# A change to a kernel

A Trainium2 kernel in raw Bass. Each change is traced through the code before it is run; then its result is given, and at the end why.

## The inputs

From the reference program:

~~~python
D_MODEL = 1024
BATCH = 1
SEQ = 1024
DEPTH = 1
DEC_BATCH = 8
DEC_SEQ = 4
PAST_LEN = 8192
PAGE_SIZE = 128
GROUP_DIM = 64
W_A = 6 * GROUP_DIM
W_B = 4 * GROUP_DIM
W_C = 6 * GROUP_DIM
D_MIX = W_A + W_B + W_C
D_IN = 2 * W_A + W_B + 3 * W_C
CONV_A_WIDTH = 31
CONV_A_HIST = CONV_A_WIDTH - 1
POOL_WINDOWS = (2, 4, 8, 16)
POOL_GROUP = W_B // len(POOL_WINDOWS)
POOL_HIST = max(POOL_WINDOWS) - 1
CONV_C_WIDTH = 3
CONV_C_HIST = CONV_C_WIDTH - 1
N_EXPERT_GROUPS = 4
EXPERTS_PER_GROUP = 4
N_EXPERTS = N_EXPERT_GROUPS * EXPERTS_PER_GROUP
TOP_K = 2
D_EXPERT = 512
LN_EPS = 1e-5
DEEPNORM_ALPHA = (2 * DEPTH) ** 0.25
DEEPNORM_BETA = (8 * DEPTH) ** -0.25
kernel_name = 'hybrid_conv_pool_shortconv_hiermoe_step'
_drawn_inputs = setup_inputs
def setup_inputs(seed: int = 0) -> dict:
    key = jax.random.key(seed)
    ks = jax.random.split(key, 32)
    f = jnp.float32
    nrm = lambda k, shape, s: jax.random.normal(k, shape, f) * s
    L = DEPTH
    return {
        'x_prompt': nrm(ks[0], (BATCH, SEQ, D_MODEL), 1.0),
        'x_sample': nrm(ks[1], (DEC_BATCH, DEC_SEQ, D_MODEL), 1.0),
        'state_conv_a': nrm(ks[2], (L, DEC_BATCH, CONV_A_HIST, W_A), 0.5),
        'state_pool_b': nrm(ks[3], (L, DEC_BATCH, POOL_HIST, W_B), 1.0),
        'state_conv_c': nrm(ks[4], (L, DEC_BATCH, CONV_C_HIST, W_C), 0.5),
        'w_in': nrm(ks[5], (L, D_MODEL, D_IN), D_MODEL ** -0.5),
        'b_in': nrm(ks[6], (L, D_IN), 0.02),
        'conv_a_w': nrm(ks[7], (L, CONV_A_WIDTH, W_A), CONV_A_WIDTH ** -0.5),
        'conv_a_b': nrm(ks[8], (L, W_A), 0.02),
        'ln_a_g': 1.0 + nrm(ks[9], (L, W_A), 0.02),
        'ln_a_b': nrm(ks[10], (L, W_A), 0.02),
        'w_pool': nrm(ks[11], (L, len(POOL_WINDOWS), POOL_GROUP, POOL_GROUP), POOL_GROUP ** -0.5),
        'pool_scale': 1.0 + nrm(ks[12], (L, W_B), 0.1),
        'conv_c_w': nrm(ks[13], (L, CONV_C_WIDTH, W_C), CONV_C_WIDTH ** -0.5),
        'w_out': nrm(ks[14], (L, D_MIX, D_MODEL), DEEPNORM_BETA * D_MIX ** -0.5),
        'b_out': nrm(ks[15], (L, D_MODEL), 0.02),
        'ln1_g': 1.0 + nrm(ks[16], (L, D_MODEL), 0.02),
        'ln1_b': nrm(ks[17], (L, D_MODEL), 0.02),
        'w_router_group': nrm(ks[18], (L, D_MODEL, N_EXPERT_GROUPS), D_MODEL ** -0.5),
        'b_router_group': nrm(ks[19], (L, N_EXPERT_GROUPS), 0.01),
        'w_router_expert': nrm(ks[20], (L, D_MODEL, N_EXPERTS), D_MODEL ** -0.5),
        'b_router_expert': nrm(ks[21], (L, N_EXPERTS), 0.01),
        'w_gate': nrm(ks[22], (L, N_EXPERTS, D_MODEL, D_EXPERT), D_MODEL ** -0.5),
        'w_up': nrm(ks[23], (L, N_EXPERTS, D_MODEL, D_EXPERT), D_MODEL ** -0.5),
        'w_down': nrm(ks[24], (L, N_EXPERTS, D_EXPERT, D_MODEL), DEEPNORM_BETA * D_EXPERT ** -0.5),
        'ln2_g': 1.0 + nrm(ks[25], (L, D_MODEL), 0.02),
        'ln2_b': nrm(ks[26], (L, D_MODEL), 0.02),
    }
def setup_inputs(seed=0):
    import zlib
    import numpy as np
    out = dict(_drawn_inputs(seed))
    spreads = {}
    factors = {'conv_a_b': 4.577,
     'ln_a_g': 20.035,
     'ln_a_b': 41.254,
     'b_out': 11.719,
     'b_router_group': 22.072,
     'b_router_expert': 20.41,
     'ln2_g': 21.992,
     'ln2_b': 21.958,
     'pool_scale': 3.786,
     'state_conv_c': 2.714}
    for name, (base, spread) in spreads.items():
        noise = np.random.default_rng([zlib.crc32(name.encode()), seed]).standard_normal(out[name].shape)
        drawn = base * np.exp(spread * noise) if base else spread * noise
        out[name] = __import__('jax').numpy.asarray(drawn.astype(out[name].dtype))
    for name, factor in factors.items():
        out[name] = (out[name] * factor).astype(out[name].dtype)
    return out
~~~

## The kernel

This version passes the check below. Parts that the changes do not touch are left out, as marked.

~~~python
from contextlib import ExitStack
import concourse.bass as bass
from concourse import mybir
F32 = mybir.dt.float32
F32R = mybir.dt.float32r
BF16 = mybir.dt.bfloat16
I32 = mybir.dt.int32
U32 = mybir.dt.uint32
ALU = mybir.AluOpType
ACT = mybir.ActivationFunctionType
AX = mybir.AxisListType.X
ds = bass.ds
P = 128
D = 1024
SEQ, DECB, DECT = 1024, 8, 4
NS = DECB * DECT
TOK = SEQ + NS
KD = D // P
NT = (TOK + P - 1) // P
GRP = TOK // 3
LASTP = SEQ - 2 * GRP
WA, WB, WC = 384, 256, 384
CA, CB, CC = WA // P, WB // P, WC // P
D_IN = 2 * WA + WB + 3 * WC
NCH = D_IN // P
TAPS, HA = 31, 30
HB = 15
HC = 2
NG, EPG = 4, 4
NE = NG * EPG
# ... lines 31 to 34 left out
MAXT = (2 * TOK + NE * (P - 1)) // P
NTAB = MAXT + 2
# ... lines 37 to 43 left out
LC, LCS = HC + SEQ, HC + DECT
OFF_B = 2 * 2 * D
OFF_C = OFF_B + CB * (LB + DECB * LBS)
OFF_STAGE = OFF_C + CC * (LC + DECB * LCS)
OFF_BC = 4 * 2 * D
RAWW = OFF_BC + 3 * D
# ... lines 50 to 56 left out
def build(nc, x_prompt, x_sample, st_a, st_b, st_c, w_in, b_in, conv_a_w, conv_a_b, ln_a_g, ln_a_b,
# ... lines 58 to 63 left out
    with ExitStack() as ctx:
# ... lines 65 to 67 left out
        def S(name):
            if name not in sems:
                sems[name] = ctx.enter_context(nc.semaphore(name))
            return sems[name]
# ... lines 72 to 74 left out
        RAW = sb("RAW", [P, RAWW], F32)
        MIX = sb("MIX", [P, KD * TOK], F32)
        F2 = sb("F2", [P, 4 * TOK], F32)
        C = sb("C", [P, 912], F32)
        TRI = sb("TRI", [P, 2, P], BF16)
# ... lines 80 to 89 left out
        pcA, pcB = const(TAPS * CA), const(37)
# ... lines 91 to 96 left out
        COL_CB, COL_G, COL_B, COL_PS, COL_CW = NCH, NCH + 3, NCH + 6, NCH + 9, NCH + 11
# ... lines 98 to 104 left out
        def ext(off, chunks, length, slen):
            a = RAW[:, off:off + chunks * length].rearrange("p (c t) -> p c t", c=chunks)
            o = off + chunks * length
            b = RAW[:, o:o + chunks * DECB * slen].rearrange("p (c b t) -> p c b t", c=chunks, b=DECB)
            return a, b
        aP, aS = ext(0, CA, LA, LAS)
        bP, bS = ext(OFF_B, CB, LB, LBS)
        cP, cS = ext(OFF_C, CC, LC, LCS)
        unit = [RAW[:, u * 2 * D:(u + 1) * 2 * D] if u < 4 else MIX[:, (u - 4) * 2 * D:(u - 3) * 2 * D]
                for u in range(6)]
        bc_g1, bc_b1, bc_bo = (RAW[:, OFF_BC + i * D:OFF_BC + (i + 1) * D] for i in range(3))
        mix = MIX[:, :].rearrange("p (c t) -> p c t", c=KD)
        gs = F2[:, 0:TOK]
        xrow = ([F2[:, 0:D], F2[:, TOK:TOK + D]] + [MIX[:, (2 + i) * D:(3 + i) * D] for i in range(NT - 3)]
                + [RAW[:, OFF_STAGE:OFF_STAGE + D]])
# ... lines 120 to 123 left out
        def mx(n):
            a = moff[0]
            moff[0] += n
            assert moff[0] <= KD * TOK
            return MIX[:, a:a + n]
        def bank(b, n=512, rows=P):
            return PS[0:rows, b, 0:n]
# ... lines 131 to 133 left out
        L = wpool[:, 0:NT * 20].rearrange("p (i c) -> p i c", i=NT)
        bn = [wpool[:, 180 + 18 * q:192 + 18 * q].rearrange("p (h s) -> p h s", h=2) for q in range(2)]
        mv = [wpool[:, 192 + 18 * q:194 + 18 * q] for q in range(2)]
        sd = [wpool[:, 194 + 18 * q:195 + 18 * q] for q in range(2)]
        rstd = [wpool[:, 195 + 18 * q:196 + 18 * q] for q in range(2)]
        nmr = [wpool[:, 196 + 18 * q:197 + 18 * q] for q in range(2)]
        ig = mx(P)
        it = mx(NTAB)
        tokid = mx(NT)
        dsc = mx(EPG)
        iint = mx(P).bitcast(I32)
        g9 = [mx(NT) for _ in range(10)]
        g36 = [mx(NT * NG).rearrange("p (i c) -> p i c", i=NT) for _ in range(8)]
        g144 = [mx(NT * NE).rearrange("p (i g j) -> p i g j", i=NT, g=NG) for _ in range(4)]
        Mb = mx(NT * NE // 2).bitcast(BF16).rearrange("p (i e) -> p i e", i=NT)
        ntf, inc, exc, ci, ci2 = (mx(NE) for _ in range(5))
        r18 = [mx(2 * NT).rearrange("p (k i) -> p k i", k=2) for _ in range(9)]
        wgt = mx(2 * NT).rearrange("p (k i) -> p k i", k=2)
        slot = mx(2 * NT).bitcast(U32).rearrange("p (k i) -> p k i", k=2)
        ohp = RAW[:, OFF_BC:OFF_BC + 2 * NT * P].rearrange("p (k i m) -> p k i m", k=2, i=NT)
        oht = RAW[:, OFF_BC + 2 * NT * P:OFF_BC + 2 * NT * (P + NTAB)].rearrange("p (k i m) -> p k i m", k=2, i=NT)
        table = mx(NTAB).bitcast(U32)
        idxc = mx(1).bitcast(U32)
        carrier = mx(3)
        xg, yrow, hid = F2[:, 0:D], F2[:, TOK:TOK + D], F2[:, 2 * TOK:2 * TOK + F]
        x1c = [RAW[:, i * D:(i + 1) * D] for i in range(8)] + [RAW[:, OFF_BC:OFF_BC + D]]
        bc_g2, bc_b2 = RAW[:, OFF_BC + D:OFF_BC + 2 * D], RAW[:, OFF_BC + 2 * D:OFF_BC + 3 * D]
        yg = [MIX[:, i * D:(i + 1) * D] for i in range(4)] + [F2[:, i * TOK:i * TOK + D] for i in range(4)]
        out_a = RAW[:, OFF_STAGE:OFF_STAGE + 3 * WA].rearrange("p (s n) -> p s n", s=3)
        out_b = RAW[:, OFF_B:OFF_B + 3 * WB].rearrange("p (s n) -> p s n", s=3)
        out_ap, out_c = (RAW[:, OFF_B + 3 * WB + i * WA:OFF_B + 3 * WB + (i + 1) * WA] for i in range(2))
        out_cp = RAW[:, OFF_STAGE + 3 * WA:OFF_STAGE + 4 * WA]
        stdev = [F2[:, 2 * TOK + g * GRP:2 * TOK + (g + 1) * GRP] for g in range(3)]
        wsum_p = [mix[:, 5 + i] for i in range(2)]
        wsum_s = [RAW[:, OFF_STAGE + i * DECB * LBS:OFF_STAGE + (i + 1) * DECB * LBS]
                  .rearrange("p (b t) -> p b t", b=DECB) for i in range(2)]
        prods = [(mix[:, 5 + c], F2[:, TOK:2 * TOK], mix[:, 6 + c] if c < CC - 1 else gs) for c in range(CC)]
        PER_A, PER_B = P // LAS, P // LBS
        squares = F2[:, 3 * TOK:4 * TOK].rearrange("p (c t) -> p c t", c=CA)
# ... lines 173 to 176 left out
        jobs = ([(f"a{j}", "state_out_a", j + 1) for j in range(3)]
# ... lines 178 to 180 left out
                + [(n, "state_out_bc", j + 5) for j, n in enumerate(("c0", "c1"))]
# ... lines 182 to 186 left out
        def taps(eng, c, n, w_of, bias, P_, S_, out, sem, base):
            for j in range(n):
                parts = [(out[:, ds(c, 1), h * 512:(h + 1) * 512],
                          P_[:, ds(c, 1), j + h * 512:j + (h + 1) * 512]) for h in range(2)]
                parts.append((out[:, ds(c, 1), SEQ:].rearrange("p a (b t) -> p (a b) t", b=DECB),
                              S_[:, ds(c, 1), :, j:j + DECT].rearrange("p a b t -> p (a b) t")))
                for h, (o, a) in enumerate(parts):
                    if j == 0 and bias is not None:
                        ins = eng.tensor_scalar(o, a, w_of(j), bias, ALU.mult, ALU.add)
                    elif j == 0:
                        ins = eng.tensor_scalar(o, a, w_of(j), None, ALU.mult)
                    else:
                        eng.wait_ge(sem, base + 3 * (j - 1) + h + 1)
                        ins = eng.scalar_tensor_tensor(o, a, w_of(j), o, ALU.mult, ALU.add)
                    ins.then_inc(sem, 1)
        N_U, N_C, N_BG = 2 * CA, 2 * CA + CB, 2 * CA + CB + 2 * CC
        LO_DVE, LO_POOL = (0, 2, 3, 4), (1, 5)
        def wait_lo(eng, e, u):
            if u in LO_DVE:
                eng.wait_ge(S("unit_lo_dve"), len(LO_DVE) * e + LO_DVE.index(u) + 1)
            else:
                eng.wait_ge(S("unit_lo_pool"), len(LO_POOL) * e + LO_POOL.index(u) + 1)
# ... lines 209 to 238 left out
        def _(sp):
# ... lines 240 to 249 left out
            def win_pair(n, b0, b1):
                for q, b in enumerate((b0, b1)):
                    sp.wait_ge(S("win_lo"), n + q - 1)
# ... lines 253 to 259 left out
            sp.wait_ge(S("win_lo"), N_BG + 1)
# ... lines 261 to 277 left out
            sp.wait_ge(S("conv_taps"), 3 * TAPS * CA)
# ... lines 279 to 285 left out
            sp.wait_ge(S("tap_products"), CC)
# ... lines 287 to 289 left out
            sp.wait_ge(S("win_lo"), NCH)
            sp.wait_ge(S("state_stored_a"), 16 * DECB)
            for dst, src in ((bc_bo, b_out), (bc_g1, ln1_g), (bc_b1, ln1_b)):
                sp.dma_start(dst, src[0:1, :].to_broadcast((P, D))).then_inc(S("ln1_rows"), 16)
# ... lines 294 to 296 left out
            sp.wait_ge(S("short_conv"), 2 * CC)
            load_t(1)
            load_t(2)
            for i in range(NT):
# ... lines 301 to 307 left out
                if i == 0:
                    for u in range(4):
                        sp.wait_ge(S("wo_lo"), u + 1)
# ... lines 311 to 327 left out
            sp.dma_start(bc_g2, ln2_g[0:1, :].to_broadcast((P, D))).then_inc(S("ln2_rows"), 16)
            sp.dma_start(bc_b2, ln2_b[0:1, :].to_broadcast((P, D))).then_inc(S("ln2_rows"), 16)
# ... lines 330 to 335 left out
        def _(pool):
# ... lines 337 to 360 left out
            pool.dma_start(brt[:, 0:NG], b_rg[0:1, :].to_broadcast((P, NG))).then_inc(S("router_in"), 16)
            pool.dma_start(brt[:, NG:], b_re[0:1, :].to_broadcast((P, NE))).then_inc(S("router_in"), 16)
            def win_lo(n, q):
                pool.wait_ge(S("win_hi"), n + 1)
                pool.tensor_tensor(win[:, q, 1], wraw[q].rearrange("p (k m) -> p k m", k=KD),
                                   win[:, q, 0].bitcast(F32), ALU.subtract).then_inc(S("win_lo"), 1)
# ... lines 367 to 374 left out
            win_lo(0, 0)
            win_lo(1, 1)
            with pool.Fori(0, CA) as c:
                win_lo(2 * c + 2, 0)
                gate_mul(c, 2 * c + 2, aP, aS, c, HA)
                win_lo(2 * c + 3, 1)
            sums = Tally(S("window_sums"))
            t, u = wsum_p, wsum_s
            def window_sum(c, i):
                lo, step = 2 ** (i + 1) - 1, 2 ** i
# ... lines 385 to 388 left out
                sums(pool.tensor_tensor(t[i % 2][:, lo:LB], a[:, lo:LB], a[:, lo - step:LB - step], ALU.add))
                sums(pool.tensor_tensor(u[i % 2][:, :, lo:LBS], b[:, :, lo:LBS], b[:, :, lo - step:LBS - step],
                                        ALU.add))
            def minus_token(c):
                pool.wait_ge(sums.sem, sums.n)
                m = mix[:, CA + c]
                for h in range(2):
# ... lines 396 to 398 left out
                    pool.tensor_tensor(m[r, 0:HB + 1], t[h][r, HB:2 * HB + 1], rc[r, c], ALU.mult
# ... lines 400 to 402 left out
                pool.tensor_tensor(m[:, 0:SEQ], m[:, 0:SEQ], bP[:, c, HB:], ALU.subtract).then_inc(S("pooled"), 1)
                ms = m[:, SEQ:].rearrange("p (b t) -> p b t", b=DECB)
                pool.tensor_tensor(ms, ms, bS[:, c, :, HB:], ALU.subtract).then_inc(S("pooled"), 1)
            def short_conv(c):
                o, p1, p2 = prods[c]
                pool.wait_ge(S("tap_products"), c + 1)
                pool.tensor_tensor(o, o, p1, ALU.add).then_inc(S("short_conv"), 1)
                pool.wait_ge(S("short_conv"), 2 * c + 1)
                pool.tensor_tensor(o, o, p2, ALU.add).then_inc(S("short_conv"), 1)
            win_lo(N_U + 2, 0)
# ... lines 413 to 415 left out
            win_lo(N_U + 3, 1)
# ... lines 417 to 420 left out
            win_lo(N_C + 2, 0)
            window_sum(1, 1)
            window_sum(1, 2)
            win_lo(N_C + 3, 1)
            gate_mul(3, N_C + 2, cP, cS, 0, HC)
            window_sum(1, 3)
            win_lo(N_C + 4, 0)
            win_lo(N_C + 5, 1)
            gate_mul(4, N_C + 4, cP, cS, 1, HC)
            minus_token(1)
            win_lo(N_BG, 0)
            short_conv(0)
            win_lo(N_BG + 1, 1)
            gate_mul(5, N_C + 6, cP, cS, 2, HC)
            short_conv(1)
            win_lo(NCH - 1, 0)
# ... lines 437 to 445 left out
            for i in range(NT):
                M = rows_of(i)
                r = trow[(i + 2) % 3][0:M]
                if i + 2 < NT:
                    mix_lo(i + 2)
                pool.wait_ge(S("x1_normed"), i + 1)
                pool.tensor_tensor(r, r, bc_g1[0:M], ALU.mult).then_inc(S("x1_scaled"), 1)
                pool.wait_ge(S("x1_scaled"), i + 1)
                pool.tensor_tensor(r, r, bc_b1[0:M], ALU.add).then_inc(S("x1_ready"), 1)
            own2 = Tally(S("route_consts"))
            pool.wait_ge(S("mix_lo"), NT)
            for dst, n, base, step, mult in ((ig, P, 0, 1, 0), (it, NTAB, 0, 1, 0), (tokid, NT, 0, P, 1),
                                             (dsc, EPG, EPG, -1, 0)):
                own2(pool.iota(dst, [[step, n]], base=base, channel_multiplier=mult,
                               allow_small_or_imprecise_dtypes=True))
            pool.memset(carrier[:, 0:1], 0.0).then_inc(S("y_free"), 1)
            pool.memset(carrier[:, 1:2], 0.0).then_inc(S("y_copied"), 1)
            def gather(t):
                pool.tensor_copy(idxc, table[:, ds(t, 1)]).then_inc(S("index_copied"), 1)
                pool.wait_ge(S("index_copied"), t + 1)
                pool.tensor_tensor(carrier[:, 0:1], epsc, epsc, ALU.add)
                pool.indirect_dma_start(xg, None, x1_dram, bass.IndirectOffsetOnAxis(ap=idxc, axis=0)
                                        ).then_inc(S("rows_in"), 16)
            def lo_unit(e, u):
                h, l = unit_parts(u)
                pool.wait_ge(S("unit_hi"), 6 * e + u + 1)
                pool.tensor_tensor(l, unit_raw(u), h.bitcast(F32), ALU.subtract).then_inc(S("unit_lo_pool"), 1)
            pool.wait_ge(S("table_ready"), 1)
            pool.wait_ge(S("x1_stored"), 16 * NT)
            gather(0)
            for u in LO_POOL:
                lo_unit(0, u)
            pool.wait_ge(S("xe_turned"), 1)
            gather(1)
            def tile(t, e, last):
                if last:
                    lo_unit(e + 1, LO_POOL[0])
                pool.wait_ge(S("xe_turned"), t + 2)
                gather(t + 2)
                pool.wait_ge(S("y_copied"), t + 2)
                pool.dma_start(y_dram[ds(t * P, P), :], yrow).then_inc(S("y_stored"), 16)
                if last:
                    lo_unit(e + 1, LO_POOL[1])
                pool.wait_ge(S("y_stored"), 16 * t + 16)
                pool.tensor_tensor(carrier[:, 1:2], epsc, epsc, ALU.add).then_inc(S("y_free"), 1)
# ... lines 491 to 496 left out
            pool.tensor_tensor(carrier[:, 2:3], epsc, epsc, ALU.add)
# ... lines 498 to 508 left out
            for i in range(NT):
                M = rows_of(i)
                pool.wait_ge(S("out_scaled"), i + 1)
                pool.tensor_tensor(x1c[i][0:M], x1c[i][0:M], bc_b2[0:M], ALU.add).then_inc(S("out_ready"), 1)
# ... lines 513 to 515 left out
        def _(act):
            act.dma_start(vec_rows[0:TAPS * CA, 0, :], conv_a_w[0].rearrange("t (c p) -> (t c) p", p=P)
# ... lines 518 to 524 left out
            act.dma_start(vec_rows[at:at + 3 * CC, 1, :], conv_c_w[0].rearrange("t (c p) -> (t c) p", p=P)
# ... lines 526 to 559 left out
            def to_gs(n, q, col_, func):
                evacuate(n, q, col_, func, lambda a, m: gs[:, a:a + m],
                         gs[:, SEQ:].rearrange("p (b t) -> p b t", b=DECB))
# ... lines 563 to 571 left out
            with act.Fori(1, CA) as c:
# ... lines 573 to 576 left out
            def window_scale(c):
                act.wait_ge(S("window_sums"), 4 if c == 0 else 12)
                m = mix[:, CA + c]
                for h in range(2):
                    r = slice(64 * h, 64 * h + 64)
                    w = winv[r, c:c + 1]
                    act.activation(m[r, HB + 1:SEQ], wsum_p[h][r, 2 * HB + 1:LB], ACT.Copy, scale=w)
                    mm = act.activation(m[r, SEQ:].rearrange("p (b t) -> p b t", b=DECB), wsum_s[h][r, :, HB:],
                                        ACT.Copy, scale=w)
                mm.then_inc(S("window_scaled"), 1)
            def tap_products(c):
                act.wait_ge(S("gate_mul"), 2 * (CA + c + 1))
                if c > 0:
                    act.wait_ge(S("short_conv"), 2 * c)
                for j in range(3):
                    w = pcol(COL_CW + j * CC + c)
                    act.activation(prods[c][j][:, 0:SEQ], cP[:, c, j:j + SEQ], ACT.Copy, scale=w)
                    mm = act.activation(prods[c][j][:, SEQ:].rearrange("p (b t) -> p b t", b=DECB),
                                        cS[:, c, :, j:j + DECT], ACT.Copy, scale=w)
                mm.then_inc(S("tap_products"), 1)
            act.wait_ge(S("rcnt_ready"), 1)
            window_scale(0)
            for c in range(CC):
                to_ext(N_C + 2 * c, 0, BLK_CG + c, cP, cS, c, HC)
                win_hi(N_C + 2 * c + 2, 0)
                if c == 2:
                    act.wait_ge(S("pooled"), 4)
                    tap_products(0)
                act.wait_ge(S("gate_mul"), 2 * (CA + c))
# ... lines 606 to 609 left out
            def state_out(name, dst, rows, n, sem):
                misc_ready(act, name)
                act.activation(dst[0:rows], bank(MB[name], n, rows), ACT.Copy).then_inc(S(sem), 1)
# ... lines 613 to 616 left out
            for name, h, dst, rows in (("b01", 0, out_b[:, 0, :], nb0 * LBS), ("b01", 1, out_b[:, 1, :], (DECB - nb0) * LBS),
                                       ("b2", 0, out_b[:, 2, :], HB)):
                act.activation(dst[0:rows], bank(MB[name], 512, rows)[:, h * WB:(h + 1) * WB], ACT.Copy
                               ).then_inc(S("state_out_bc"), 1)
            state_out("a3", out_ap, HA, WA, "state_out_bc")
            for c in range(CB):
                for g in range(3):
                    misc_ready(act, f"p{c}{g}")
                    act.activation(mix[:, CA + c, g * GRP:(g + 1) * GRP], bank(MB[f"p{c}{g}"], GRP), ACT.Copy,
                                   scale=pcol(COL_PS + c)).then_inc(S("pool_out"), 1)
            tap_products(1)
            act.wait_ge(S("multiplied"), N_BG + 1)
            win_hi(NCH - 1, 0)
            def square(g):
                act.wait_ge(S("centred"), 3 * (g + 1))
                if g > 0:
                    misc_ready(act, f"v{g - 1}")
                act.activation(squares, mix[:, 0:CA, g * GRP:(g + 1) * GRP], ACT.Square).then_inc(S("squared"), 1)
            act.wait_ge(S("win_lo"), NCH - 1)
# ... lines 636 to 649 stand in the diff
                    m = mix[:, c, g * GRP:(g + 1) * GRP]
                    act.activation(m, m, ACT.Silu, bias=pcol(COL_B + c), scale=pcol(COL_G + c)
                                   ).then_inc(S("swished"), 1)
            def wo_hi(u):
                act.wait_ge(S("xT_used" if u < 3 else "multiplied"), u + 1 if u < 3 else NCH)
                act.wait_ge(S(f"wo_raw{u}"), 16)
                act.activation(unit_parts(u)[0], unit_raw(u), ACT.Copy).then_inc(S("wo_hi"), 1)
            def mix_hi(i):
                M = rows_of(i)
                act.activation(mhl[:, i % 2, 0, :, 0:M], mix[:, :, i * P:i * P + M], ACT.Copy).then_inc(S("mix_hi"), 1)
            swish(0)
            wo_hi(0)
            swish(1)
            wo_hi(1)
            swish(2)
            act.wait_ge(S("pool_out"), 6)
            act.wait_ge(S("short_done"), 3 * CC)
            mix_hi(0)
            wo_hi(2)
            wo_hi(3)
            mix_hi(1)
            def turn_copy(i):
                M = rows_of(i)
# ... lines 673 to 747 left out
        def _(dve):
# ... lines 749 to 772 left out
            dve.tensor_copy(pcA, bank(4, TAPS * CA)).then_inc(S("vectors_ready"), 1)
            dve.tensor_copy(pcB, bank(4)[:, P:P + 37]).then_inc(S("vectors_ready"), 1)
            dve.wait_ge(S("small_turned"), 6)
            for h in range(2):
                dve.tensor_copy(aS[:, :, 4 * h:4 * h + 4, 0:HA],
                                bank(5 + h, 360).rearrange("p (c b t) -> p c b t", c=CA, b=4)
# ... lines 779 to 781 left out
            dve.tensor_copy(cS[:, :, :, 0:HC], bank(7)[:, 256:304].rearrange("p (c b t) -> p c b t", c=CC, b=DECB)
                            ).then_inc(S("history_in"), 1)
            def conv_a(c):
                dve.wait_ge(S("gate_mul"), 2 * (c + 1))
                taps(dve, c, TAPS, lambda j: pcA[:, ds(j * CA + c, 1)], pcol(COL_CB + c), aP, aS, mix,
                     S("conv_taps"), 3 * TAPS * c)
            with dve.Fori(0, CA) as c:
                conv_a(c)
            for g in range(3):
                misc_ready(dve, f"m{g}")
                for c in range(CA):
                    m = mix[:, c, g * GRP:(g + 1) * GRP]
                    dve.scalar_tensor_tensor(m, bank(MB[f"m{g}"], GRP), -1.0 / WA, m, ALU.mult, ALU.add
                                             ).then_inc(S("centred"), 1)
            def norm_a(g):
# ... lines 797 to 799 left out
                for c in range(CA):
                    m = mix[:, c, g * GRP:(g + 1) * GRP]
                    dve.tensor_tensor(m, m, stdev[g], ALU.mult).then_inc(S("ln_a_norm"), 1)
            def short_mul(c):
                dve.wait_ge(S("multiplied"), N_BG + c + 1)
                dve.wait_ge(S("short_conv"), 2 * (c + 1))
                for g in range(3):
                    m = mix[:, 5 + c, g * GRP:(g + 1) * GRP]
# ... lines 808 to 825 stand in the diff
            def stats(i, r, sem):
                q, M = i % 2, rows_of(i)
                for h in range(2):
                    dve.bn_stats(bn[q][0:M, h], r[:, h * 512:(h + 1) * 512]).then_inc(S("bn_steps" + sem), 1)
                dve.wait_ge(S("bn_steps" + sem), 2 * (i + 1))
                dve.bn_aggr(mv[q][0:M], bn[q][0:M].rearrange("p h s -> p (h s)")).then_inc(S("stats" + sem), 1)
            def scales(i, sem):
# ... lines 833 to 836 left out
                dve.scalar_tensor_tensor(nmr[q][0:M], mv[q][0:M, 0:1], -1.0, rstd[q][0:M], ALU.mult, ALU.mult
                                         ).then_inc(S("norm" + sem), 1)
            def logits(i):
                M = rows_of(i)
                dve.wait_ge(S("routed"), i + 1)
                dve.tensor_tensor(L[0:M, i, :], bank(6, NG + NE, M), brt[0:M], ALU.add).then_inc(S("logits"), 1)
            for i in range(NT):
# ... lines 844 to 846 left out
                dve.scalar_tensor_tensor(r, r, ALPHA, bc_bo[0:M], ALU.mult, ALU.add).then_inc(S("residual"), 1)
                dve.wait_ge(S("residual"), i + 1)
                dve.wait_ge(S("out_multiplied"), i + 1)
                for h in range(2):
                    dve.tensor_tensor(r[:, h * 512:(h + 1) * 512], bank(2 * (i % 2) + h, rows=M),
                                      r[:, h * 512:(h + 1) * 512], ALU.add).then_inc(S("out_taken"), 1)
# ... lines 853 to 861 left out
            step = Tally(S("route_steps"))
            def do(ins):
                dve.wait_ge(step.sem, step(ins))
            def over(a, n):
                return a.rearrange("p (i o) -> p i o", o=1).to_broadcast((P, NT, n))
            def last4(a):
                return a.rearrange("p (o c) -> p o c", o=1).to_broadcast((P, NT, NG))
            dve.wait_ge(S("logits"), NT)
            dve.wait_ge(S("logits_cleared"), 1)
            dve.wait_ge(S("route_consts"), 4)
            G, E = L[:, :, 0:NG], L[:, :, NG:]
            def first_max(v, top, eq, ohv, m):
                do(dve.tensor_reduce(top, v, AX, ALU.max))
                do(dve.tensor_tensor(eq, v, over(top, NG), ALU.is_equal))
                do(dve.tensor_tensor(eq, eq, last4(dsc), ALU.mult))
                do(dve.tensor_reduce(m, eq, AX, ALU.max))
                do(dve.tensor_tensor(ohv, last4(dsc), over(m, NG), ALU.is_equal))
            gmax, gsum, gp, v1, dv, ex, v2, m9, w1, rs = g9
# ... lines 880 to 883 left out
            do(dve.tensor_tensor(prod, E.rearrange("p i (g j) -> p i g j", g=NG),
                                 ohg.rearrange("p i (g o) -> p i g o", o=1).to_broadcast((P, NT, NG, EPG)), ALU.mult))
            do(dve.tensor_reduce(esel, prod.rearrange("p i g j -> p i j g"), AX, ALU.add))
            first_max(esel, v1, eq, oh1, m9)
            do(dve.scalar_tensor_tensor(esel2, oh1, -3.0e38, esel, ALU.mult, ALU.add))
            first_max(esel2, v2, eq, oh2, m9)
            dve.tensor_tensor(dv, v2, v1, ALU.subtract).then_inc(S("logits_less"), 1)
            for OH, oh in ((OH1, oh1), (OH2, oh2)):
                do(dve.tensor_tensor(OH, ohg.rearrange("p i (g o) -> p i g o", o=1).to_broadcast((P, NT, NG, EPG)),
                                     oh.rearrange("p i (o j) -> p i o j", o=1).to_broadcast((P, NT, NG, EPG)), ALU.mult))
            flat = [o.rearrange("p i g j -> p i (g j)") for o in (OH1, OH2)]
            do(dve.tensor_tensor(Mb, flat[0], flat[1], ALU.add))
# ... lines 896 to 898 left out
            do(dve.tensor_reduce(gsum, ge, AX, ALU.add))
            do(dve.reciprocal(gp, gsum))
            do(dve.tensor_scalar(rs, ex, 1.0, None, ALU.add))
            do(dve.reciprocal(rs, rs))
            do(dve.tensor_tensor(wgt[:, 0], rs, gp, ALU.mult))
            do(dve.tensor_tensor(wgt[:, 1], wgt[:, 0], ex, ALU.mult))
# ... lines 905 to 907 left out
            do(dve.tensor_scalar(ciI, counts_ps, float(P - 1), None, ALU.add))
            do(dve.tensor_scalar(ci2I, ciI, 7, None, ALU.logical_shift_right))
            do(dve.tensor_scalar(ntf, ci2I, 1.0, None, ALU.max))
            do(dve.tensor_tensor_scan(inc, ones[:, 0:NE], ntf, 0.0, ALU.mult, ALU.add))
            do(dve.tensor_tensor(exc, inc, ntf, ALU.subtract))
            dve.tensor_copy(NTI[:, 0:NE], exc).then_inc(S("counts_ready"), 1)
            dve.tensor_scalar(NTI[:, NE:2 * NE], inc, -1.0, None, ALU.add).then_inc(S("counts_ready"), 1)
            dve.tensor_scalar(NTI[:, 2 * NE:], inc[:, NE - 1:], -1.0, float(YT), ALU.mult, ALU.add
                              ).then_inc(S("counts_ready"), 1)
            rank, base, ri, rhi, rhf, rlo, rlf, tcol, slf = r18
            rk = bank(7, NT * NE).rearrange("p (i e) -> p i e", i=NT)
            pe3 = [x.rearrange("p i g j -> p i (g j)") for x in (prod, prod2)]
            for c in range(2):
                do(dve.tensor_tensor(pe3[0], rk, flat[c], ALU.mult))
                do(dve.tensor_reduce(rank[:, c], pe3[0], AX, ALU.add))
                do(dve.tensor_tensor(pe3[1], flat[c], exc.rearrange("p (o e) -> p o e", o=1).to_broadcast((P, NT, NE)),
                                     ALU.mult))
                do(dve.tensor_reduce(base[:, c], pe3[1], AX, ALU.add))
            rI, rhI, rlI = ri.bitcast(I32), rhi.bitcast(I32), rlo.bitcast(I32)
            do(dve.tensor_copy(rI, rank))
            do(dve.tensor_scalar(rhI, rI, 7, None, ALU.logical_shift_right))
            do(dve.tensor_scalar(rlI, rI, P - 1, None, ALU.bitwise_and))
            do(dve.tensor_tensor(tcol, base, rhI, ALU.add))
            do(dve.tensor_copy(rlf, rlI))
            do(dve.scalar_tensor_tensor(slf, tcol, float(P), rlf, ALU.mult, ALU.add))
            do(dve.tensor_copy(slot, slf))
            dve.wait_ge(S("x1_ready"), NT)
            four = (P, 2, NT, NTAB)
            do(dve.tensor_tensor(oht, it.rearrange("p (k i m) -> p k i m", k=1, i=1).to_broadcast(four),
                                 tcol.rearrange("p k (i m) -> p k i m", m=1).to_broadcast(four), ALU.is_equal))
            do(dve.tensor_tensor(oht, oht, tokid.rearrange("p (k i m) -> p k i m", k=1, m=1).to_broadcast(four),
                                 ALU.mult))
            for c in range(2):
                dve.tensor_tensor(ohp[:, c], ig.rearrange("p (i m) -> p i m", i=1).to_broadcast((P, NT, P)),
                                  rlf[:, c].rearrange("p (i m) -> p i m", m=1).to_broadcast((P, NT, P)),
                                  ALU.is_equal).then_inc(S("one_hot"), 1)
            dve.wait_ge(S("table_sum"), 1)
            dve.tensor_copy(table, bank(6, NTAB)).then_inc(S("table_ready"), 1)
            def lo_unit(e, u):
                h, l = unit_parts(u)
                dve.wait_ge(S("unit_hi"), 6 * e + u + 1)
                dve.tensor_tensor(l, unit_raw(u), h.bitcast(F32), ALU.subtract).then_inc(S("unit_lo_dve"), 1)
            for u in LO_DVE:
                lo_unit(0, u)
            def xe_lo(t):
                dve.wait_ge(S("xe_hi"), t + 1)
                dve.tensor_tensor(xe[:, 1], PS[:, 2:4, :].rearrange("p b (k m) -> p (b k) m", k=4),
                                  xe[:, 0].bitcast(F32), ALU.subtract).then_inc(S("xe_lo"), 1)
            xe_lo(0)
            def tile(t, e, last):
                def hidden(h):
                    dve.wait_ge(S("silu_done"), 2 * t + h + 1)
                    v = hid[:, h * 256:(h + 1) * 256]
                    dve.tensor_tensor(v, v, bank(h)[:, 256:512], ALU.mult).then_inc(S("hidden"), 1)
                def he_lo(h):
                    dve.wait_ge(S("he_hi"), 2 * t + h + 1)
                    dve.tensor_tensor(he[:, 1, 2 * h:2 * h + 2, :],
# ... lines 965 to 968 left out
                if last:
                    lo_unit(e + 1, 0)
                hidden(1)
                if last:
                    lo_unit(e + 1, 2)
                he_lo(1)
                xe_lo(t + 1)
                if last:
                    for u in (3, 4):
                        lo_unit(e + 1, u)
            expert_tiles(dve, tile)
            dve.wait_ge(S("ln2_rows"), 32)
            def finish(i):
                M = rows_of(i)
                dve.wait_ge(S("out_normed"), i + 1)
                dve.tensor_tensor(x1c[i][0:M], x1c[i][0:M], bc_g2[0:M], ALU.mult).then_inc(S("out_scaled"), 1)
            for i in range(NT):
# ... lines 986 to 989 left out
                for c in range(2):
                    dve.scalar_tensor_tensor(o, yg[2 * (i % 4) + c][0:M], wgt[0:M, c, i:i + 1], o, ALU.mult, ALU.add
# ... lines 992 to 1001 left out
        def _(pe):
# ... lines 1003 to 1005 left out
            for i in range(NT):
# ... lines 1007 to 1010 left out
                for c in range(KD):
                    mm = turn(bank(2 * q + c // 4)[:, (c % 4) * P:(c % 4) * P + M], xrow[i][0:M, c * P:(c + 1) * P], M)
                mm.then_inc(S("x_turned"), 1)
            pe.wait_ge(S("vectors_in"), 16 * 7)
            turn(bank(4, TAPS * CA), vec_rows[0:TAPS * CA, 0, :], TAPS * CA).then_inc(S("small_turned"), 1)
            turn(bank(4)[:, P:P + 37], vec_rows[0:37, 1, :], 37).then_inc(S("small_turned"), 1)
            pe.wait_ge(S("states_in"), 16 * 4)
            for h in range(2):
                for c in range(CA):
                    mm = turn(bank(5 + h)[:, c * 120:(c + 1) * 120], hist_a[0:120, h, c * P:(c + 1) * P], 120)
                mm.then_inc(S("small_turned"), 1)
            for c in range(CB):
                mm = turn(bank(7)[:, c * 120:(c + 1) * 120], hist_b[0:120, c * P:(c + 1) * P], 120)
            mm.then_inc(S("small_turned"), 1)
            for c in range(CC):
                mm = turn(bank(7)[:, 256 + c * 16:256 + (c + 1) * 16], hist_c[0:16, c * P:(c + 1) * P], 16)
            mm.then_inc(S("small_turned"), 1)
            def project(n, q, between=(), used=None):
                pe.wait_ge(S("win_lo"), n + 1)
                for c in range(KD):
                    for small in between[c - 1] if 0 < c <= len(between) else ():
                        small()
                    for ws, xs_ in ((0, 0), (0, 1), (1, 0)):
                        for g in range(3):
                            mm = pe.matmul(bank(3 * q + g, GRP), win[:, q, ws, c, :],
                                           xT[:, xs_, c, g * GRP:(g + 1) * GRP],
                                           start=(c == 0 and ws + xs_ == 0), stop=(c == KD - 1 and ws == 1))
                    if used and c in (1, 3, 5):
                        mm.then_inc(S(used), 1)
                mm.then_inc(S("multiplied"), 1)
            pe.wait_ge(S("x_lo"), 2 * NT)
            project(0, 0)
            pe.wait_ge(S("vectors_ready"), 2)
            pe.wait_ge(S("history_in"), 4)
            project(1, 1)
            with pe.Fori(1, (N_BG) // 2) as i:
                for q in range(2):
                    pe.wait_ge(S("projected"), 2 * i + q - 1)
                    project(2 * i + q, q)
# ... lines 1050 to 1055 left out
            def summed(name, src):
                o = job(name)
                for c in range(CA):
                    mm = pe.matmul(o[:, 0:GRP], ones, src(c), start=(c == 0), stop=(c == CA - 1))
                mm.then_inc(S("misc_done"), 1)
            def turn_rows(name, *srcs, chunks):
                o = job(name)
                for h, src in enumerate(srcs):
                    for c in range(chunks):
                        r = src(c)
                        mm = turn(o[0:r.shape[1], (h * chunks + c) * P:(h * chunks + c + 1) * P], r, P)
                mm.then_inc(S("misc_done"), 1)
# ... lines 1068 to 1070 left out
            def state_a(j):
                return lambda: turn_rows(f"a{j}", lambda c: sequences(aS, c, PER_A * j, min(PER_A, DECB - PER_A * j)), chunks=CA)
            def state(name, chunks, *srcs):
                return lambda: turn_rows(name, *srcs, chunks=chunks)
            def pool_linear(c, g):
                return lambda: pe.matmul(job(f"p{c}{g}")[:, 0:GRP], wpool[:, c * P:(c + 1) * P],
                                         mix[:, CA + c, g * GRP:(g + 1) * GRP], start=True, stop=True
                                         ).then_inc(S("misc_done"), 1)
            def mean(g):
                def run():
                    pe.wait_ge(S("conv_taps"), 3 * TAPS * CA)
                    summed(f"m{g}", lambda c: mix[:, c, g * GRP:(g + 1) * GRP])
                return run
            def variance(g):
                def run():
                    pe.wait_ge(S("squared"), g + 1)
                    summed(f"v{g}", lambda c: squares[:, c])
                return run
            pe.wait_ge(S("gate_mul"), 2 * CA)
            pe.wait_ge(S("pooled"), 4)
            pe.wait_ge(S("wpool_in"), 64)
            pe.wait_ge(S("projected"), N_BG - 1)
            project(N_BG, 0, ((state_a(0), state_a(1)),
                              (state_a(2), state("b01", CB, lambda c: sequences(bS, c, 0, nb0),
                                                 lambda c: sequences(bS, c, nb0, DECB - nb0))),
                              (state("b2", CB, lambda c: bP[:, c, SEQ:]),),
                              (state("a3", CA, lambda c: aP[:, c, SEQ:]), pool_linear(0, 0)),
                              (pool_linear(0, 1), pool_linear(0, 2)), (pool_linear(1, 0), pool_linear(1, 1)),
                              (pool_linear(1, 2),)))
            pe.wait_ge(S("projected"), N_BG)
# ... lines 1101 to 1109 stand in the diff
                pe.wait_ge(S("router_in"), 64)
                if i > 0:
                    pe.wait_ge(S("logits"), i)
                for c in range(KD):
                    mm = pe.matmul(bank(6, NG + NE, M), x1T[:, c, 0:M], wrt[:, c * 20:(c + 1) * 20],
                                   start=(c == 0), stop=(c == KD - 1))
                mm.then_inc(S("routed"), 1)
            def turn_x1(i):
# ... lines 1118 to 1121 left out
                for c in range(KD):
                    mm = turn(bank(4 + c // 4)[:, (c % 4) * P:(c % 4) * P + M],
                              trow[(i + 2) % 3][0:M, c * P:(c + 1) * P], M)
                mm.then_inc(S("x1_turned"), 1)
            for i in range(NT):
# ... lines 1127 to 1130 left out
                for c in range(KD):
                    if i == 0 and c % 2 == 0:
                        pe.wait_ge(S("wo_lo"), c // 2 + 1)
                    for ms, ws in ((0, 0), (0, 1), (1, 0)):
                        for h in range(2):
                            mm = pe.matmul(bank(2 * (i % 2) + h, rows=M), mhl[:, i % 2, ms, c, 0:M],
                                           wo[:, ws, c, h * 512:(h + 1) * 512],
                                           start=(c == 0 and ms + ws == 0), stop=(c == KD - 1 and ms == 1))
                mm.then_inc(S("out_multiplied"), 1)
# ... lines 1140 to 1150 left out
            for i in range(NT - 1):
                n = NT - 1 - i
                pe.matmul(rk.rearrange("p (i e) -> p i e", i=NT)[:, i + 1:, :], TRI[:, 1, :],
                          Mb[:, i:i + 1, :].to_broadcast((P, n, NE)), start=False, stop=(i == NT - 2),
                          skip_group_check=True)
            for i in range(NT):
                mm = pe.matmul(bank(7)[:, NT * NE:(NT + 1) * NE], TRI[:, 1, :], Mb[:, i, :],
                               start=(i == 0), stop=(i == NT - 1), skip_group_check=True)
            mm.then_inc(S("ranked"), 1)
            for c in range(2):
                pe.wait_ge(S("one_hot"), c + 1)
                for i in range(NT):
                    M = rows_of(i)
                    mm = pe.matmul(bank(6, NTAB), ohp[0:M, c, i], oht[0:M, c, i],
                                   start=(c + i == 0), stop=(c == 1 and i == NT - 1))
            mm.then_inc(S("table_sum"), 1)
            def turn_xe(t):
                pe.wait_ge(S("rows_in"), 16 * t + 16)
                for c in range(KD):
                    mm = turn(bank(2 + c // 4)[:, (c % 4) * P:(c % 4 + 1) * P], xg[:, c:D:KD], P)
                mm.then_inc(S("xe_turned"), 1)
            def turn_hid(h):
                for c in (2 * h, 2 * h + 1):
                    mm = turn(bank(4)[:, c * P:(c + 1) * P], hid[:, c * P:(c + 1) * P], P)
                mm.then_inc(S("hid_turned"), 1)
            turn_xe(0)
            def tile(t, e, last):
                pe.wait_ge(S("xe_lo"), t + 1)
                for h in range(2):
                    for c in range(KD):
                        if h == 0 and c % 2 == 0:
                            wait_lo(pe, e, c // 2)
                        for xs_, ws in ((0, 0), (0, 1), (1, 0)):
                            w = wo[:, ws, c, :].rearrange("p (s f) -> p s f", s=2)[:, :, h * 256:(h + 1) * 256]
                            mm = pe.matmul(bank(h), xe[:, xs_, c, :], w, start=(c == 0 and xs_ + ws == 0),
                                           stop=(c == KD - 1 and xs_ == 1))
                        if h == 0 and c == KD - 1:
                            mm.then_inc(S("first_half"), 1)
                        if h == 1 and c % 2 == 1:
                            mm.then_inc(S("unit_used"), 1)
# ... lines 1191 to 1197 left out
                for c in range(KF):
                    for hs, ws in ((0, 0), (0, 1), (1, 0)):
                        for h in range(2):
                            mm = pe.matmul(bank(5 + h), he[:, hs, c, :], wd[:, ws, c, h * 512:(h + 1) * 512],
                                           start=(c == 0 and hs + ws == 0), stop=(c == KF - 1 and hs == 1))
                    if c % 2 == 1:
                        mm.then_inc(S("unit_used"), 1)
# ... lines 1205 to 1215 left out
_OUTS = [(1, SEQ, D), (DECB, DECT, D), (1, 1, HA, WA), (1, DECB, HA, WA), (1, 1, HB, WB), (1, DECB, HB, WB),
# ... lines 1217 to 1233 left out
~~~

## The check

Each version is built for the chip and then run in the instruction-level simulator with its race detector on. The run must end, and the outputs must be finite and agree with the reference within bounds. A version can fail by a data race, a semaphore race, a deadlock, NaN or inf, wrong values, a read of memory that it has not written, or a refusal by the build. The simulator fills memory that was never written with NaN and refuses most reads of bytes that still belong to an earlier tile.

## Change 1, to the kernel above

~~~diff
--- before.py
+++ after.py
@@ -636,14 +636,17 @@
             square(0)
             state_out("c0", out_c, DECB * LCS, WC, "state_out_bc")
             state_out("c1", out_cp, HC, WC, "state_out_bc")
-            square(1)
-            tap_products(2)
-            square(2)
-            act.wait_ge(S("win_lo"), NCH)
-            for g in range(3):
+            def deviation(g):
                 misc_ready(act, f"v{g}")
                 act.activation(stdev[g], bank(MB[f"v{g}"], GRP), ACT.Sqrt, bias=epsc, scale=1.0 / WA
                                ).then_inc(S("stdev_a"), 1)
+            square(1)
+            act.wait_ge(S("win_lo"), NCH)
+            deviation(0)
+            square(2)
+            deviation(1)
+            tap_products(2)
+            deviation(2)
             def swish(g):
                 for c in range(CA):
                     act.wait_ge(S("ln_a_norm"), 3 * g + c + 1)
@@ -808,18 +811,16 @@
                     dve.scalar_tensor_tensor(m, bank(3 * (c % 2) + g, GRP), pcol(BLK_BG + c), m, ALU.add, ALU.mult
                                              ).then_inc(S("short_done"), 1)
             short_mul(0)
+            short_mul(1)
             for g in range(3):
                 norm_a(g)
-            short_mul(1)
+            short_mul(2)
             def wo_lo(u):
                 dve.wait_ge(S("wo_hi"), u + 1)
                 dve.tensor_tensor(unit_parts(u)[1], unit_raw(u), unit_parts(u)[0].bitcast(F32), ALU.subtract
                                   ).then_inc(S("wo_lo"), 1)
-            wo_lo(0)
-            wo_lo(1)
-            short_mul(2)
-            wo_lo(2)
-            wo_lo(3)
+            for u in range(4):
+                wo_lo(u)
             dve.wait_ge(S("pool_out"), 6)
             dve.memset(L[:, NT - 1, :], 0.0).then_inc(S("logits_cleared"), 1)
             dve.wait_ge(S("ln1_rows"), 48)
@@ -1101,9 +1102,9 @@
             pe.wait_ge(S("gate_mul"), 2 * (CA + CC))
             project(N_BG + 1, 1, ((mean(0),), (mean(1),), (mean(2),),
                                   (state("c0", CC, lambda c: sequences(cS, c, 0, DECB)),
-                                   state("c1", CC, lambda c: cP[:, c, SEQ:])), (variance(0),), (), ()))
+                                   state("c1", CC, lambda c: cP[:, c, SEQ:])), (variance(0),), (), (variance(1),)))
             pe.wait_ge(S("short_done"), 3)
-            project(N_BG + 2, 0, ((variance(1),), (), (), (variance(2),)), "xT_used")
+            project(N_BG + 2, 0, ((variance(2),),), "xT_used")
             def route(i):
                 M = rows_of(i)
                 pe.wait_ge(S("x1T_ready"), i + 1)
~~~

### Trace

1. The diff, hunk by hunk.
- Hunk 1 (ScalarE): the Sqrt loop becomes `deviation(g)`. The old order was `square(1)`, `tap_products(2)`, `square(2)`, wait `win_lo >= NCH`, three Sqrt. The new order is `square(1)`, wait `win_lo >= NCH`, `deviation(0)`, `square(2)`, `deviation(1)`, `tap_products(2)`, `deviation(2)`. It touches `squares`, `stdev[g]`, `prods[2]`, the misc banks, and the semaphores `misc_done`, `stdev_a`, `short_conv`, `tap_products`, `centred`.
- Hunk 2 (VectorE): `short_mul(1)` moves ahead of `norm_a(0..2)`; `short_mul(2)` moves ahead of all four `wo_lo`. It touches banks 0-5, `mix[:, 5..7]`, `short_done`, `multiplied`, `wo_hi`, `wo_lo`.
- Hunk 3 (TensorE): `variance(1)` moves into the last slot of `project(N_BG + 1)`; `variance(2)` moves into the first slot of `project(N_BG + 2)`. It touches `squared`, `misc_done`, `multiplied`, `xT_used`.

2. Constants: CA = 3, CB = 2, CC = 3, NCH = 2176/128 = 17, N_U = 6, N_C = 8, N_BG = 14, GRP = 352. `project(14)` uses banks 0-2, `project(15)` banks 3-5, `project(16)` banks 0-2. `between[c - 1]` runs before chunk c: `variance(0)` before c = 5 of projection 15, `variance(1)` before c = 7, `variance(2)` before c = 1 of projection 16. The job order stays m0, m1, m2, c0, c1, v0, v1, v2, so the `misc_done` numbers keep their meaning.

3. Does `win_lo >= 17`, now ahead of `square(2)`, close a cycle? GpSimd runs `win_lo(14)`, `short_conv(0)`, `win_lo(15)`, `gate_mul(5, ...)`, `short_conv(1)`, `win_lo(16)`.
- `short_conv(1)` needs `tap_products >= 2`, given by `tap_products(1)`, which precedes `square(0)`.
- `win_lo(16)` needs `win_hi >= 17`, given by `win_hi(NCH - 1, 0)` after `multiplied >= 15`, also before `square(0)`.
Everything it needs lies earlier on ScalarE, so the wait is met.

4. ScalarE against TensorE on the variances.
- `square(0)` waits `centred >= 3`; `variance(0)` waits `squared >= 1`.
- `square(1)` waits v0 done, then overwrites `squares`; `variance(1)` waits `squared >= 2`.
- `deviation(0)` waits v0 only.
- Projection 15 then ends: `multiplied` = 16.
- `square(2)` waits `centred >= 9` and v1 done; `variance(2)` waits `squared >= 3`.
- `deviation(1)` waits v1, `deviation(2)` waits v2.
Each overwrite of `squares` is behind `misc_ready(act, f"v{g - 1}")`, and `centred` reaches 9 from m0..m2 before VectorE starts any `short_mul`. The chain has no loop.

5. VectorE's new order: does `short_mul(1)` block something it needs? It waits `multiplied >= 16` and `short_conv >= 4`. Projection 15 now contains `variance(1)`, which needs `square(1)`, which needs `centred >= 6` and v0; neither depends on `norm_a`. `short_conv >= 4` follows from step 3. TensorE's `short_done >= 3` before projection 16 comes from `short_mul(0)`, needing `multiplied >= 15` and `short_conv >= 2`, both early. `short_done` still counts c = 0, 1, 2 in order, so 3 still means banks 0-2 are free. `tap_products(2)` waits `gate_mul >= 12` and `short_conv >= 4`, both met. `short_mul(2)` waits `multiplied >= 17` and `short_conv >= 6`; `short_conv(2)` is not printed and sits after `win_lo(16)`, fed by `tap_products(2)`. Projection 16 needs `win_lo >= 17`, `square(2)` and a misc bank. No `wo_lo` is needed by either, and `wo_hi(0)` follows `swish(0)`, which needs only `norm_a(0)`. This part runs to the end.

6. Misc bank reuse. `job(name)`, `MB` and the list `jobs` are mostly left out. The printed entries pair each job with the semaphore and count of its consumer, such as `("state_out_bc", j + 5)` for c0 and c1. Banks 0-5 belong to the projections, which leaves 6 and 7. Consumers in ScalarE order: c0 and c1 are copied out before `square(1)`, `deviation(0)` comes before `square(2)`. If v1 reuses c1's bank, that copy precedes `square(1)`. If v2 reuses v0's bank, `deviation(0)` now precedes `square(2)`. A wait of v1 on `stdev_a >= 1` would also be met, since `deviation(0)` depends only on v0 and step 3. In the old order all Sqrt came after `square(2)`, so the new order frees v0's bank no later relative to v2. No printed line gives a cycle.

7. `stdev[g]` is `F2[:, 2112 + 352g : 2464 + 352g]`, bytes 8448 to 12672; `squares` is `F2[:, 3168:4224]`, `p1` is `F2[:, 1056:2112]`, `gs` is `F2[:, 0:1056]`. All are disjoint. Why does the Sqrt wait for `win_lo >= NCH`? The definition of `wraw` is left out; the last reader of `wraw` is `win_lo(16)`, and that wait still stands before `deviation(0)`. `square(0)` waits `win_lo >= NCH - 1`, unchanged. `norm_a` lines 797-799 are left out; `stdev_a` still counts g = 0, 1, 2 in order.

8. `tap_products(2)` moved later. `prods[0]` = (mix5, p1, mix6), `prods[1]` = (mix6, p1, mix7), `prods[2]` = (mix7, p1, gs).
- It writes mix7 and p1, last read by `short_conv(1)`, covered by `act.wait_ge(S("short_conv"), 2 * c)` = 4.
- It writes `gs`, last read by `gate_mul(5)`, covered by `gate_mul >= 12`.
- It reads `cP[:, 2]`, `cS[:, 2]` in RAW from OFF_C. Can a load into `unit[u]`, `RAW[0:8192]` for u < 4, now overwrite these first? The loads are left out. The printed SP waits include `tap_products >= CC` and `short_conv >= 6`, which count instructions and so move with the later position.
The later position only adds waits ahead of it.

9. `short_mul(1)` updates mix6 in place and reads banks 3-5. mix6 was read as p2 by `short_conv(0)` and finished by `short_conv(1)`, covered by `short_conv >= 4`. Could it collide in PSUM? TensorE is then on banks 0-2 and a misc bank; ScalarE's Sqrt reads a misc bank. The Trainium skill, "PSUM — Partial Sum Buffer", states that collisions arise on the same bank and quadrant, and that different banks run clean. `norm_a` touches mix0-2 and `stdev`, which neither neighbour on VectorE writes.

10. `wo_lo(0..3)` now all follow `short_mul(2)`. Moving them later delays `wo_lo >= u + 1` for SP and TensorE without removing an order. Does the output projection into banks 0-3 stay behind the `short_mul` reads? `mix_hi(0)` waits `short_done >= 9`, and `wo_lo >= 1` now implies it too. `wo_hi(1)` precedes `swish(2)` and the wait `short_done >= 9` on ScalarE, yet `wo_hi(u)` waits only on `xT_used`, `multiplied` and `wo_raw{u}`; the one printed SP wait on `wo_lo` comes after `short_conv >= 6`, and `short_mul(2)` needs nothing behind it. `xT_used` still fires at c = 1, 3, 5.

11. Weighing. No wait was removed, no count changed, and each semaphore keeps its increment order. The wait chains of steps 3 to 5 resolve. The riskiest new access is the earlier Sqrt write into `stdev[0]`, closed by `act.wait_ge(S("win_lo"), NCH)` directly ahead of it; next is the earlier `variance(1)` write into a misc bank, whose guard is in unprinted lines. The forecast is a pass, with a deadlock or race through the unprinted job logic as the remaining risk.

Verdict before the run: it passes the check (chance of passing: 77 in 100).

### Result

The version failed with a data race.

~~~text
RaceCondition: Single-core race (core 0)
READ(MIX) without proper synchronization with prior op WRITE(MIX) which is Activation instruction #150, but this READ is only synchronized with Activation instructions through #149.
Prior Instruction I-1205 : ACT Activation wait:S[ln_a_norm]>=1 out=[dt.float32@MIX_set:[[8448, 128], [1, 352]]] in=[dt.float32@MIX_set:[[8448, 128], [1, 352]], dt.float32@C_set+628:[[912, 128], [1, 1]], dt.float32@C_set+625:[[912, 128], [1, 1]], 0] func=ActivationFunctionType.Silu  update:S[swished]++1
Current Instruction I-1230 : ACT Activation wait:S[short_done]>=9 out=[dt.float32r@WD_set+4096:[[8192, 128], [1, 1024]]] in=[dt.float32@MIX_set:[[8448, 128], [1056, 8], [1, 128]], 0, 1, 0] func=ActivationFunctionType.Copy  update:S[mix_hi]++1
~~~

## Trying a fix

The message names ScalarE's Silu I-1205 (#150), the first of `swish(0)`, and `mix_hi(0)`, I-1230, whose read of MIX is ordered only through #149. Both are on ScalarE, and the read waits only for `short_done >= 9`. Before the change VectorE ran `wo_lo(0)` and `wo_lo(1)` ahead of `short_mul(2)`. `wo_lo(1)` waits `wo_hi >= 2`, which follows `swish(1)`, so `short_done >= 9` also meant those Silus had finished. Moving `short_mul(2)` ahead of every `wo_lo` removed that order. A repair must supply completion of the Silu writes. Columns 0:256 need group 0, and `mix_hi(2)` reads 256:384, across 352. One wait for all `3 * CA` = 9 counts of `swished` before `mix_hi(0)` covers every tile and keeps the new VectorE order.

~~~diff
--- before.py
+++ after.py
@@ -668,4 +668,5 @@
             act.wait_ge(S("pool_out"), 6)
             act.wait_ge(S("short_done"), 3 * CC)
+            act.wait_ge(S("swished"), 3 * CA)
             mix_hi(0)
             wo_hi(2)
~~~

All nine Silus precede the wait on ScalarE and each adds one to `swished`, so the count reaches 9 without help from anything behind the wait. Their inputs need only `ln_a_norm`, which VectorE issues before `short_mul(2)`, so no cycle arises. The remaining risk is another access in left-out lines that leaned on the same indirect order through `wo_hi`, or an unprinted use of `swished`. A pass is clearly the likelier outcome. Chance of passing: 87 in 100.

The patched version passed the check.

The run confirms that the wait on `swished` closes the race and that no other fault shows in the simulator; the patched version was not run on a chip. The patch cures the fault and keeps all three hunks. For `mix_hi(0)` and `mix_hi(1)` a count of 3 would do, so 9 adds order on groups 1 and 2 that these two reads do not need. The statement above that the read waits only for `short_done >= 9` leaves out the wait `pool_out >= 6` just before it. That wait counts ScalarE copies that come before the Silus, so it orders none of the Silus.

## Why change 1 failed

The deciding rule comes from the message: when both run on ScalarE, a read still needs a wait or an explicit drain that covers the earlier write. Before the change the path ran through `wo_hi(1)`, `wo_lo(1)`, `short_mul(2)` and `short_done >= 9`.

Harm on a chip is not settled (not run). The Trainium skill, "VectorE: DVE Perf Modes", reports stale same-engine reads between consecutive operations, including a ScalarE accumulator output used as the next `scale`, and says one intervening VectorE operation removes the stale read. Here eight activations separate the last Silu of `swish(0)` from the read, so harm looks unlikely, but this read was not tried on a chip.

The trace in hindsight. Step 10 went wrong: "Moving them later delays `wo_lo >= u + 1` for SP and TensorE without removing an order." It followed what `wo_lo` increments and ignored what it waits for. The step cited `mix_hi(0)` waiting `short_done >= 9`, but only for the PSUM banks. It never listed the writers of the `mix` columns that `mix_hi(0)` reads. Chunks 0 to 2 come from ScalarE's own Silus, and no printed line of the failing version waits on `swished`.

Step 5's "No `wo_lo` is needed by either" tested only for deadlock. Step 11's "No wait was removed" holds for the text, but an order carried by a moved wait was lost. Its ranking of the `stdev[0]` write as the riskiest access missed `mix_hi(0)`. The constants of step 2 and the byte range of step 7 recount correctly. The patched version passed, so the deadlock that step 11 left as a risk did not appear.

To carry over. When an increment is moved ahead of waits on its own engine, list what those waits used to imply for every consumer of that semaphore. Then recheck each buffer the consumer reads, including bytes written earlier on the consumer's own engine.
